# A change to a kernel

A Trainium2 kernel in raw Bass. Each change is traced through the code before it is run; then its result is given, and at the end why.

## The inputs

From the reference program:

~~~python
D_MODEL = 4096
BATCH = 1
SEQ = 256
DEPTH = 1
D_MIX = D_MODEL
MLSTM_WIDTH = D_MIX // 2
MLSTM_HEADS = 4
MLSTM_V_DIM = MLSTM_WIDTH // MLSTM_HEADS
MLSTM_QK_DIM = MLSTM_V_DIM // 2
MLSTM_QK_WIDTH = MLSTM_HEADS * MLSTM_QK_DIM
MLSTM_CHUNK = 64
CONV_WIDTH = 4
NSA_WIDTH = D_MIX - MLSTM_WIDTH
NSA_HEAD_DIM = 128
NSA_HEADS = NSA_WIDTH // NSA_HEAD_DIM
NSA_KV_GROUPS = 4
NSA_HPG = NSA_HEADS // NSA_KV_GROUPS
NSA_KV_WIDTH = NSA_KV_GROUPS * NSA_HEAD_DIM
CMP_BLOCK = 32
CMP_STRIDE = 16
SLC_BLOCK = 64
SLC_TOP_N = 16
WINDOW = 512
QUERY_BLOCK = 64
FORCE_BONUS = 1000.0
REL_BUCKETS = 32
REL_MAX_EXACT = REL_BUCKETS // 2
REL_MAX_DISTANCE = 1024
RMS_EPS = 1e-6
NEG_LOGIT = -1e30
SPLIT_SIZES = (
    MLSTM_QK_WIDTH, MLSTM_QK_WIDTH, MLSTM_WIDTH, MLSTM_WIDTH, MLSTM_WIDTH,
    MLSTM_HEADS, MLSTM_HEADS,
    NSA_WIDTH,
    NSA_KV_WIDTH, NSA_KV_WIDTH,
    NSA_KV_WIDTH, NSA_KV_WIDTH,
    NSA_KV_WIDTH, NSA_KV_WIDTH,
    3 * NSA_HEADS,
    NSA_WIDTH,
)
def setup_inputs(seed: int = 0) -> dict:
    key = jax.random.key(seed)
    ks = jax.random.split(key, 16)
    nrm = jax.random.normal
    f32 = jnp.float32
    return {
        "x": nrm(ks[0], (BATCH, SEQ, D_MODEL), f32),
        "norm_gain": 1.0 + 0.02 * nrm(ks[1], (D_MODEL,), f32),
        "w_in": nrm(ks[2], (D_MODEL, IN_COLS), f32) * D_MODEL ** -0.5,
        "w_conv": nrm(ks[3], (CONV_WIDTH, 2 * MLSTM_QK_WIDTH), f32) * CONV_WIDTH ** -0.5,
        "b_igate": 0.1 * nrm(ks[4], (MLSTM_HEADS,), f32),
        "b_fgate": 3.0 + 0.5 * nrm(ks[5], (MLSTM_HEADS,), f32),
        "mlstm_norm_gain": 1.0 + 0.02 * nrm(ks[6], (MLSTM_WIDTH,), f32),
        "cmp_k_pos": 0.1 * nrm(ks[7], (CMP_BLOCK, NSA_HEAD_DIM), f32),
        "cmp_k_w1": nrm(ks[8], (CMP_BLOCK, NSA_HEAD_DIM, NSA_HEAD_DIM), f32) * (CMP_BLOCK * NSA_HEAD_DIM) ** -0.5,
        "cmp_k_w2": nrm(ks[9], (NSA_HEAD_DIM, NSA_HEAD_DIM), f32) * NSA_HEAD_DIM ** -0.5,
        "cmp_v_pos": 0.1 * nrm(ks[10], (CMP_BLOCK, NSA_HEAD_DIM), f32),
        "cmp_v_w1": nrm(ks[11], (CMP_BLOCK, NSA_HEAD_DIM, NSA_HEAD_DIM), f32) * (CMP_BLOCK * NSA_HEAD_DIM) ** -0.5,
        "cmp_v_w2": nrm(ks[12], (NSA_HEAD_DIM, NSA_HEAD_DIM), f32) * NSA_HEAD_DIM ** -0.5,
        "rel_bias": 0.5 * nrm(ks[13], (REL_BUCKETS, NSA_HEADS), f32),
        "w_out": nrm(ks[14], (D_MIX, D_MODEL), f32) * D_MIX ** -0.5,
        "final_norm_gain": 1.0 + 0.02 * nrm(ks[15], (D_MODEL,), f32),
    }
def setup_inputs(seed=0):
    import zlib
    import numpy as np
    out = dict(_drawn_inputs(seed))
    spreads = {}
    factors = {'norm_gain': 3.787,
     'b_igate': 8.0,
     'mlstm_norm_gain': 7.184,
     'cmp_k_pos': 8.0,
     'cmp_k_w1': 2.716,
     'cmp_k_w2': 2.771,
     'cmp_v_pos': 5.289,
     'final_norm_gain': 2.826}
    for name, (base, spread) in spreads.items():
        noise = np.random.default_rng([zlib.crc32(name.encode()), seed]).standard_normal(out[name].shape)
        drawn = base * np.exp(spread * noise) if base else spread * noise
        out[name] = jnp.asarray(drawn.astype(out[name].dtype))
    for name, factor in factors.items():
        out[name] = (out[name] * factor).astype(out[name].dtype)
    return out
~~~

## The kernel

This version passes the check below. Parts that the changes do not touch are left out, as marked.

~~~python
import math
from contextlib import ExitStack
import numpy as np
import concourse.bass as bass
from concourse import mybir
F32 = mybir.dt.float32
F32R = mybir.dt.float32r
ALU = mybir.AluOpType
ACT = mybir.ActivationFunctionType
AX = mybir.AxisListType.X
P = 128
T = 256
TT = T // P
D = 4096
KT_IN = D // P
BW = 512
PAIRS = KT_IN // 2
RING = 4
LOADED = 32
LOOKAHEAD = 3
HEADS_M, QK_M, V_M = 4, 256, 512
GROUPS, HPG, DH = 4, 4, 128
# ... lines 23 to 26 left out
NEG = -1e30
C_MQ, C_MK, C_MV, C_MO, C_MZ = 0, 1024, 2048, 4096, 6144
# ... lines 29 to 34 left out
N_SMALL = N_IF + N_GATE
B_KV, B_Q0, B_NSA, B_MLSTM, B_OUT = 0, 6, 7, 15, 30
N_OUT = D // BW
SMALL_PAIRS, CMP_PAIRS = 4, 4
EXTRA = SMALL_PAIRS + 2 * CMP_PAIRS
SMALL_K = KT_IN // SMALL_PAIRS
# ... lines 41 to 60 left out
MIX_M = PAIRS // 2
TWOS = 3
SEVEN = tuple(range(6))
ORDER = (6, 7, 0, 8, 1, 9, 2, 10, 3, 11, 4, 12, 5, 13, 14, 15)
S1, S2, S3, S4 = range(4)
# ... lines 66 to 72 stand in the diff
EARLY_COLS = (("tri", P), ("fold", N_SMALL), ("pos", 2 * CMP_L), ("w2", 2 * P), ("b_if", N_IF))
CONST_COLS = (("ident", P), ("diag_mask", P), ("cmp_01", TT * N_CMP), ("gain_mix", KT_IN),
              ("conv", 16 * 4), ("bias_c", TT * N_CMP * HEADS_A))
UNIT_ORDER = [(hh, 1) for hh in range(HPG)] + [(hh, 0) for hh in range(HPG)]
BATCHES = ((1, (0, 1), 1), (1, (2, 3), 3), (0, (0, 1, 2, 3), 7))
# ... lines 78 to 80 left out
    return next(j for j, (_, _, last) in enumerate(BATCHES) if u <= last)
class Count:
    def __init__(self):
        self.base, self.n, self.i, self.per = 0, 0, None, 0
    def enter(self, i, per):
        self.base, self.n, self.i, self.per = self.base + self.n, 0, i, per
    def leave(self, turns):
        assert self.n == self.per, (self.n, self.per)
        self.base, self.n, self.i = self.base + self.per * turns, 0, None
# ... lines 90 to 94 left out
def hybrid_layer(nc, x, x_cols_first, w_all, final_norm_gain,
                 consts, early_consts, toe_bias, out):
    ctx = ExitStack()
    with ctx:
        def sb(name, cols, dt=F32, parts=P):
            return ctx.enter_context(nc.sbuf_tensor(name, [parts, cols], dt))
        def sem(name):
            return ctx.enter_context(nc.semaphore(name))
# ... lines 103 to 108 left out
        def bank(name):
            return ctx.enter_context(nc.psum_tensor(name, [P, 512], F32))
        g_sig = by_head("g_sig", N_GATE)
        align(4 * P)
        lhs_hi = sb("lhs_hi", KT_IN * T, F32R)[:, :].rearrange("p (k t) -> p k t", t=T)
# ... lines 114 to 123 left out
        lhs_lo = nc.alloc_sbuf_tensor_at("lhs_lo", [P, KT_IN * T], F32R, offset=lhs_lo_start)[
# ... lines 125 to 134 left out
        def at(name, kib, cols, dt=F32, parts=P):
            return nc.alloc_sbuf_tensor_at(name, [parts, cols], dt,
                                           offset=arena_start + int(kib * KIB))
# ... lines 138 to 144 stand in the diff
        def by_group(m):
# ... lines 146 to 148 left out
        Z = 33
        stage = at("stage", Z, TT * BW)[:, :].rearrange("p (a c) -> p a c", a=TT)
        ebuf = at("ebuf", Z + 4, TT * BW)[:, :].rearrange("p (a c) -> p a c", a=TT)
        gate_buf = at("gate_buf", Z + 8, TT * BW)[:, :].rearrange("p (a c) -> p a c", a=TT)
        toe = at("toe", Z + 12, HPG * T)
        v_split = at("v_split", Z + 16, 2 * 2 * TT * BW, F32R)[:, :].rearrange(
            "p (j s a c) -> p j s a c", s=2, j=2, a=TT)
        v_hi, v_lo = v_split[:, :, 0], v_split[:, :, 1]
# ... lines 157 to 162 left out
        hm = at("hm", Z + 12, TT * BW)[:, :].rearrange("p (a c) -> p a c", a=TT)
        m_wide = at("m_wide", Z + 32, 8 * P)[:, :].rearrange("p (i m) -> p i m", m=P)
        PADT = T + 3
        conv_in = at("conv_in", Z + 16, 4 * PADT)[:, :].rearrange("p (c t) -> p c t", t=PADT)
        qk = at("qk", Z + 20.25, 4 * T)[:, :].rearrange("p (c t) -> p c t", t=T)
        qk_sig = flat(ebuf).rearrange("p (c t) -> p c t", t=T)
        qk_hi, qk_lo = [at(n, Z + 24.25 + 4 * i, 4 * T, F32R)[:, :].rearrange(
            "p (c t) -> p c t", t=T) for i, n in enumerate(("qk_hi", "qk_lo"))]
        mv_hi, mv_lo = [at(n, Z + 32.25 + 4 * i, TT * BW, F32R)[:, :].rearrange(
            "p (a c) -> p a c", a=TT) for i, n in enumerate(("mv_hi", "mv_lo"))]
        neg_m = at("neg_m", Z + 40.25, HEADS_M * T)[:, :].rearrange("p (h t) -> p h t", t=T)
        neg_m_diag = at("neg_m_diag", Z + 44.25, HEADS_M * T)[:, :].rearrange(
            "p (h t) -> p h t", t=T)
# ... lines 176 to 184 stand in the diff
        t_raw = at("t_raw", Z + 40, 3 * BW)
# ... lines 186 to 188 left out
        kv_s_hi, kv_s_lo = forms("kv_s_hi", 0, F32R), forms("kv_s_lo", Z + 4, F32R)
        kv_t_hi, kv_t_lo = at("kv_t_hi", Z + 48.25, 4 * BW, F32R), at("kv_t_lo", Z + 32, 4 * BW, F32R)
# ... lines 191 to 196 stand in the diff
        gain_f = at("gain_f", Z, D)
# ... lines 198 to 213 left out
        ident, tri, diag_mask = const["ident"], const["tri"], const["diag_mask"]
# ... lines 215 to 221 left out
        rstd = sb("rstd", TT)
# ... lines 223 to 239 left out
        def small_parts(m, s):
# ... lines 241 to 247 stand in the diff
            return (own[0:2], own[2:4]), seven
# ... lines 249 to 255 stand in the diff
            return by[:, 0:GROUPS * NP16].rearrange("p (g n) -> p g n", n=NP16).unsqueeze(1
# ... lines 257 to 261 left out
        def transposed_tiles(u):
            _, t = UNIT_ORDER[u]
# ... lines 264 to 266 left out
        def in_batch(m, u):
            hh, _ = UNIT_ORDER[u]
# ... lines 269 to 283 left out
        pe_used = sem("pe_used")
        acc0_full = sem("acc0_full")
        acc0_free = sem("acc0_free")
        acc1_free = sem("acc1_free")
# ... lines 288 to 296 left out
        toe_in = sem("toe_in")
        tr_done = sem("tr_done")
# ... lines 299 to 301 left out
        v_split_lo = sem("v_split_lo")
# ... lines 303 to 321 left out
        conv_e = sem("conv_e")
        conv_r = sem("conv_r")
# ... lines 324 to 332 left out
        hm_done = sem("hm_done")
        mo_e = sem("mo_e")
        mo_r = sem("mo_r")
# ... lines 336 to 338 left out
        mz_e = sem("mz_e")
        mz_r = sem("mz_r")
        mz_done = sem("mz_done")
        ym_done = sem("ym_done")
# ... lines 343 to 348 left out
        kv_x_done = sem("kv_x_done")
# ... lines 350 to 356 stand in the diff
        t13_raw = sem("t13_raw")
# ... lines 358 to 363 left out
        t_used = sem("t_used")
        x1_copied = sem("x1_copied")
        two_sums_done = sem("two_sums_done")
        seven_free = sem("seven_free")
# ... lines 368 to 375 left out
        block = ctx.enter_context(nc.Block())
        Y_COLS = D // 4
        LAST = (N_OUT - 1) * BW
# ... lines 379 to 394 stand in the diff
            for slot, piece in entries:
                found.setdefault(slot, []).append(piece)
            return found
        @block.sync
        def _(sp):
            def slot_of(s, k=0, n=2):
                return w_raw[:, (2 * s + k) * BW:(2 * s + k + n) * BW]
            def fetch(q, s, cols=2 * BW):
                if not isinstance(q, int) or q >= RING:
                    sp.wait_ge(lo_done, q - RING + 1)
# ... lines 405 to 464 left out
        def _(pe):
# ... lines 466 to 486 left out
            def stream(b, parity, pieces=None, free=None):
                if free is None and (not isinstance(b, int) or b >= 2):
                    free = ((acc0_free, b - 1), (acc1_free, b - 1))
                for c in range(PAIRS):
                    for piece in (pieces or {}).get(c, ()):
                        piece()
                    pair(b, c, parity, free)
# ... lines 494 to 650 left out
            def window_key_block():
                pe.wait_ge(pre_dve, 10)
                transpose_stage(T_WK, 4)
            stream(3, 1, {2: [small_t], 3: [key_block], 5: [hidden_t], 9: [compressed, running_sum],
# ... lines 655 to 665 stand in the diff
                        toks = slice(t * P, (t + 1) * P)
                        last = passes(banks(p)[0][h][t][:, :],
# ... lines 668 to 686 stand in the diff
                def w_sum(i):
# ... lines 688 to 690 left out
                passes(own[0][0][:, :], x_tile(0, 1), w_tile(0, 1), False, False).then_inc(pe_used, 1)
# ... lines 692 to 695 left out
                passes(own[1][0][:, :], x_sum(S4), w_tile(1, 1), False, False).then_inc(pe_used, 1)
                pe.wait_ge(t24_lo, n + 1)
# ... lines 698 to 709 stand in the diff
            pe.wait_ge(pre_dve, 10)
            two(KV, ((kv_s_lo_done, 1),))
# ... lines 712 to 818 left out
            def head(h, blocks, last={}):
                pieces = head_pieces(h)
                pieces[2] = last
                for n in range(blocks):
                    stream(4 * h + B_MLSTM + n, 1 - n % 2, pieces.get(n))
            def mix_columns(c):
                if c == MIX_M:
# ... lines 826 to 841 stand in the diff
                    mix_columns(MIX_EARLY + c - MIX_LATE)
# ... lines 843 to 845 left out
            for p in range(TWOS):
                if p == 0:
                    pe.wait_ge(acc0_free, B_OUT)
                    pe.wait_ge(acc1_free, B_OUT)
# ... lines 850 to 867 left out
        def _(act):
            chain = Count()
            extra = 0
            def link(ins):
                chain.n += 1
                ins.then_inc(act_chain, 1)
                act.wait_ge(act_chain, chain.value())
# ... lines 875 to 878 left out
            def split(q, s, turn):
                if not isinstance(q, int) or q >= RING:
                    act.wait_ge(pe_used, q - RING + 1)
                act.wait_ge(w_loaded[s], turn)
                if isinstance(q, int) and q in SMALL_Q:
                    split_small(s)
                    return
                cols = slice(s * 2 * BW, (s + 1) * 2 * BW)
                act.activation(w_hi[:, cols], w_raw[:, cols], ACT.Copy).then_inc(hi_done, 1)
# ... lines 888 to 891 left out
            def take(b, parity, dst):
                act.wait_ge(acc0_full, b + 1)
                act.activation(dst, acc[parity][0][:, :], ACT.Copy,
                               scale=rstd[:, 0:1]).then_inc(acc0_free, 1)
            def stream(b, pieces=None, first=False):
                for c in range(PAIRS):
                    if not first:
                        slot(b, c)
                    for piece in (pieces or {}).get(c, ()):
                        piece()
                    if first:
                        slot(b, c)
# ... lines 904 to 909 left out
            def staged_values(b, dst):
                act.wait_ge(acc1_free, b + 1)
                act.wait_ge(acc0_free, b + 1)
                act.activation(dst, stage[:, :, :], ACT.Copy).then_inc(v_split_hi, 1)
# ... lines 914 to 1016 left out
            def copy_x1(p, dst):
                act.wait_ge(t_used, seven_before(p + 1, 0))
                act.activation(dst, banks(p)[1][P1][:, :], ACT.Copy).then_inc(x1_copied, 1)
            def kv_sums_hi(f):
                act.wait_ge(kv_s_raw_done, SUM_ORDER.index(f) + 1)
                act.activation(kv_s_hi[:, f], kv_s_raw[:, f], ACT.Copy).then_inc(kv_s_hi_done, 1)
            stream(3, {3: [lambda: transposed(T_SK, lambda i: k_hi[:, 0, 2 * i:2 * i + 2, NP16:])],
                       4: [small_exponentials], 6: [hidden_exponentials], 9: [compressed_hi],
                       7: [lambda: kv_sums_hi(SUM_ORDER[0])], 8: [lambda: kv_sums_hi(SUM_ORDER[1])],
                       10: [lambda: kv_sums_hi(SUM_ORDER[2])], 11: [lambda: kv_sums_hi(SUM_ORDER[3])],
# ... lines 1027 to 1056 stand in the diff
                def exponentials(u):
# ... lines 1058 to 1065 left out
                def weights_hi(u):
                    hh, _ = UNIT_ORDER[u]
# ... lines 1068 to 1123 left out
            def head_pieces(h):
# ... lines 1125 to 1141 left out
                def qk_hi_part():
                    act.wait_ge(qk_done, h + 1)
                    act.activation(qk_hi[:, :, :], qk[:, :, :], ACT.Copy).then_inc(qk_hi_done, 1)
                def sw_hi_part():
                    act.wait_ge(sw_done, h + 1)
                    act.activation(sw_hi[:, :], sw[:, :], ACT.Copy).then_inc(sw_hi_done, 1)
                def output_gate():
                    act.wait_ge(acc1_free, b + 2)
                    act.wait_ge(acc0_free, b + 2)
                    act.activation(ebuf[:, :, :], stage[:, :, :], ACT.Exp, scale=-1.0
                                   ).then_inc(mo_e, 1)
                def squares():
                    act.wait_ge(ho_done, h + 1)
                    for t in range(TT):
# ... lines 1156 to 1161 stand in the diff
                                     (1, lambda: staged_values(b, mv_hi[:, :, :]))),
                        2: piece_map((1, output_gate), (7, squares))}
            def silu_gate(h):
                act.wait_ge(hr_done, h + 1)
                act.wait_ge(acc1_free, 4 * h + (B_MLSTM + 3))
                act.wait_ge(acc0_free, 4 * h + (B_MLSTM + 3))
                act.activation(ebuf[:, :, :], stage[:, :, :], ACT.Exp, scale=-1.0
                               ).then_inc(mz_e, 1)
            def head(h, blocks, last={}, before={}):
                b, pieces = 4 * h + B_MLSTM, head_pieces(h)
# ... lines 1172 to 1177 left out
                for n in range(blocks):
                    stream(b + n, pieces.get(n))
# ... lines 1180 to 1187 stand in the diff
            head(HEADS_M - 1, 3, {c + 2: [lambda c=c: mix_hi(c)] for c in range(MIX_EARLY)},
                 {SUMS + i: [lambda f=f: input_sums_hi(f)] for i, f in enumerate(SUM_ORDER)})
            x_cols = x[0].rearrange("(a p) d -> p a d", p=P)
            def fetch_residual(n, i):
                act.dma_start(xres[:, i], x_cols[:, :, bass.ds(n * BW, BW)]).then_inc(xr_in[i], 16)
# ... lines 1193 to 1195 left out
            def squares(n):
# ... lines 1197 to 1255 left out
        def _(dve):
            chain = Count()
            extra = 0
            def link(ins):
                chain.n += 1
                ins.then_inc(dve_chain, 1)
                dve.wait_ge(dve_chain, chain.value())
# ... lines 1263 to 1267 left out
            def lo(q, s):
                dve.wait_ge(hi_done, q + 1)
                if isinstance(q, int) and q in SMALL_Q:
                    lo_small(s)
                    return
                cols = slice(s * 2 * BW, (s + 1) * 2 * BW)
                dve.tensor_tensor(w_lo[:, cols], w_raw[:, cols], w_hi[:, cols].bitcast(F32),
                                  ALU.subtract).then_inc(lo_done, 1)
# ... lines 1276 to 1278 left out
            def take(b, parity, dst):
                dve.wait_ge(pe_used, b * PAIRS + (PAIRS + extra))
                dve.tensor_scalar(dst, acc[parity][1][:, :], rstd[:, 1:2], None,
                                  ALU.mult).then_inc(acc1_free, 1)
            def stream(b, pieces=None, first=False):
                for c in range(PAIRS):
                    if not first:
                        slot(b, c)
                    for piece in (pieces or {}).get(c, ()):
                        piece()
                    if first:
                        slot(b, c)
# ... lines 1291 to 1298 left out
            def two(m, lead):
                return (lambda i: lead(m[0])[:, 2 * i:2 * i + 2, 0:T],
                        lambda i: lead(m[1])[:, 2 * i:2 * i + 2, 0:T])
            def staged_values(event, hi, dst):
                dve.wait_ge(v_split_hi, event + 1)
                dve.tensor_tensor(dst, stage[:, :, :], hi.bitcast(F32), ALU.subtract
                                  ).then_inc(v_split_lo, 1)
            def sigmoid(ready, buf, done, slots, each=False):
                flat_buf = flat(buf)
                def piece(i):
                    if i == 0:
                        dve.wait_ge(*ready)
                        link(dve.tensor_scalar(flat_buf, flat_buf, 1.0, None, ALU.add))
                    part = flat_buf[:, i * 256:(i + 1) * 256]
                    last = dve.reciprocal(part, part)
                    if i == 3 or each:
                        last.then_inc(done, 1)
                return [(n, lambda i=i: piece(i)) for i, n in enumerate(slots)]
# ... lines 1317 to 1449 left out
            def stabiliser():
                dve.wait_ge(pre_pe, 5)
                m = bx[:, 8:16].rearrange("p (a h) -> p a h", a=TT)
                dve.tensor_scalar(m_neg.rearrange("p h a -> p a h"), m, -1.0, None, ALU.mult)
# ... lines 1454 to 1460 stand in the diff
                            S4: (a12, raw[:, S2], ALU.subtract)}[f]
                if f in (S2, S4):
                    dve.wait_ge(done, SUM_ORDER.index({S2: S1, S4: S2}[f]) + 1)
                dve.tensor_tensor(raw[:, f], a, b, op).then_inc(done, 1)
            def kv_input(c):
                if c == 0:
                    dve.wait_ge(ht_lo, PAIRS)
                pair = slice(2 * c, 2 * c + 2)
                dve.tensor_tensor(kv_x[:, pair, :], lhs_hi[:, pair, :].bitcast(F32),
                                  lhs_lo[:, pair, :].bitcast(F32), ALU.add).then_inc(kv_x_done, 1)
# ... lines 1471 to 1498 left out
            def lo_seven(p, j):
# ... lines 1500 to 1523 left out
                dve.tensor_tensor(sum_lo[:, 0:2 * BW], sum_raw[:, 0:2 * BW],
                                  sum_hi[:, 0:2 * BW].bitcast(F32), ALU.subtract).then_inc(t13_lo, 1)
# ... lines 1526 to 1531 left out
                dve.wait_ge(t24_hi, n + 1)
# ... lines 1533 to 1569 stand in the diff
            take(B_Q0, 0, stage[:, 1, :])
            def group_pieces(g):
                def logits(u):
# ... lines 1573 to 1575 left out
                    if u == 0:
                        dve.wait_ge(toe_in, g * 16 + 16)
# ... lines 1578 to 1657 left out
            def head_pieces(h):
                b = 4 * h + B_MLSTM
                def conv_inputs():
                    dve.wait_ge(tr_hi, h + (T_MQK + 1))
                    link(dve.tensor_copy(conv_in[:, 2:4, 3:PADT], tiles(bx[:, :])))
                    dve.memset(spare[:, 2:3], 0.0).then_inc(tr_lo, 1)
                def conv(j):
                    for c in range(4):
                        w = conv_w[:, bass.ds(h * 8 + ((c // 2) * 8 + c % 2) * 4 + j, 1)]
# ... lines 1667 to 1677 left out
                def qk_lo_part():
# ... lines 1679 to 1690 left out
                def normalise(t):
# ... lines 1692 to 1701 left out
                    if t == 1:
                        last.then_inc(hm_done, 1)
                def output_gate():
                    dve.wait_ge(hm_done, h + 1)
# ... lines 1706 to 1711 stand in the diff
                                     (14, qk_lo_part)),
                        1: piece_map((0, scores),
                                     (1, lambda: staged_values(h + 2, mv_hi[:, :, :],
                                                               mv_lo[:, :, :])),
                                     (2, scores_lo),
# ... lines 1717 to 1728 stand in the diff
            def head(h, blocks, last={}, before={}):
                b, pieces = 4 * h + B_MLSTM, head_pieces(h)
# ... lines 1731 to 1736 left out
                for n in range(blocks):
# ... lines 1738 to 1747 stand in the diff
                    dve.wait_ge(az_free, GROUPS + 1)
                tile_sum(f, mix_t, s_raw, s_raw_done)
            def input_sum_lo(f):
                dve.wait_ge(s_hi_done, SUM_ORDER.index(f) + 1)
# ... lines 1752 to 1754 left out
            sums = {SUMS - 2 + i: [lambda f=f: input_sum(f)] for i, f in enumerate(SUM_ORDER)}
# ... lines 1756 to 1865 left out
        def _(pool):
            chain = Count()
            def link(ins):
                chain.n += 1
                ins.then_inc(pool_chain, 1)
                pool.wait_ge(pool_chain, chain.value())
# ... lines 1872 to 1894 left out
            def head(h):
                pool.wait_ge(conv_r, h + 1)
                pool.tensor_tensor(qk[:, :, :], qk[:, :, :], qk_sig, ALU.mult
                                   ).then_inc(qk_done, 1)
                pool.wait_ge(ssm_done, h + 1)
                link(pool.tensor_tensor(hr[:, :], ssm[:, :], eps_m[:, :], ALU.add))
                link(pool.tensor_tensor(hr[:, :], hr[:, :], inv_m[:, :], ALU.mult))
                pool.tensor_tensor(hr[:, :], hr[:, :], m_half[:, :], ALU.pow).then_inc(hr_done, 1)
                pool.wait_ge(mz_r, h + 1)
                pool.tensor_tensor(gate_buf[:, :, :], stage[:, :, :], ebuf[:, :, :], ALU.mult
                                   ).then_inc(mz_done, 1)
# ... lines 1906 to 1910 left out
            for t in range(TT):
                pool.wait_ge(ssf_sum, t + 1)
# ... lines 1913 to 1919 stand in the diff
    nf = np.maximum(n, exact).astype(np.float32)
# ... lines 1921 to 1923 left out
def constants(mlstm_norm_gain, cmp_k_pos, cmp_v_pos, w_conv, cmp_k_w2, cmp_v_w2, b_igate, b_fgate,
# ... lines 1925 to 1932 left out
    found = dict(
        ident=np.eye(P, dtype=np.float32), tri=tri,
# ... lines 1935 to 1940 left out
        conv=w_conv.reshape(4, 16, P).transpose(2, 1, 0).reshape(P, 64),
# ... lines 1942 to 1949 left out
    toe = np.where((dist >= 0)[:, :, None], rel_bias[buckets(dist)], np.float32(NEG))
    return toe.transpose(0, 2, 1).reshape(P, HEADS_A * T).astype(np.float32)
def weight_stream(w_in, w_out, cmp_k_w1, cmp_v_w1):
    def block(w, col, order=range(PAIRS)):
        pairs = w[:, col].reshape(PAIRS, 2, P, BW).transpose(0, 2, 1, 3).reshape(PAIRS, P, 2 * BW)
        return [pairs[c] for c in order]
    def run(start):
        return np.arange(start, start + BW)
# ... lines 1958 to 1969 left out
    pairs = kv[0] + kv[1]
# ... lines 1971 to 1975 left out
    for g in range(GROUPS):
        pairs += block(w_in, run(C_AZ + g * BW))
        if g < GROUPS - 1:
# ... lines 1979 to 1986 stand in the diff
    pairs += outs[0]
# ... lines 1988 to 2009 left out
        toe_bias=key_bias(rel_bias))
# ... lines 2011 to 2021 left out
~~~

## The check

Each version is built for the chip and then run in the instruction-level simulator with its race detector on. The run must end, and the outputs must be finite and agree with the reference within bounds. A version can fail by a data race, a semaphore race, a deadlock, NaN or inf, wrong values, a read of memory that it has not written, or a refusal by the build. The simulator fills memory that was never written with NaN and refuses most reads of bytes that still belong to an earlier tile.

## Change 1, to the kernel above

~~~diff
--- before.py
+++ after.py
@@ -66,7 +66,11 @@
 SUM_ORDER, SUMS = (S1, S3, S2, S4), 10
 P1, P5, P6, P7 = range(4)
 TWO_STEPS = 2 * PAIRS
-KV = -1
+KV, M1, M2 = -3, -2, -1
+SEVEN_M = (0, 1)
+ORDER_M = (2, 3, 4, 0, 5, 6, 7, 8, 9, 1, 10, 11, 12, 13, 14, 15)
+def quads(p):
+    return (SEVEN_M, ORDER_M) if p in (M1, M2) else (SEVEN, ORDER)
 GAINS = 8
 WARM = 8
 XT_CHUNKS = ((0, 2), (2, 4), (4, 6), (6, 8), (8, 12), (12, 16), (16, 20), (20, 24), (24, 28), (28, 32))
@@ -138,7 +142,7 @@
         wide = at("wide", 0, TT * D)
         x_nat = wide[:, :].rearrange("p (a d) -> p a d", a=TT)
         mix_t = wide[:, 0:D].rearrange("p (k t) -> p k t", t=T)
-        mix_m = wide[:, D:2 * D].rearrange("p (a c) -> p a c", a=TT)
+        mix_m = wide[:, D:2 * D].rearrange("p (h a c) -> p h a c", h=HEADS_M, a=TT)
         res = x_nat
         cin = [[at(f"cmp_{kind}_{part}", (2 * i + j) * 5.5, CIN, F32R)[:, :]
                 for j, part in enumerate(("hi", "lo"))] for i, kind in enumerate("kv")]
@@ -176,9 +180,8 @@
         wexp = at("wexp", Z + 48.25, 384)
         sw = at("sw", Z + 49.75, 384)
         sw_hi, sw_lo = [at(n, Z + 51.25 + 1.5 * i, 384, F32R) for i, n in enumerate(("sw_hi", "sw_lo"))]
-        def forms(name, kib, dt):
-            return at(name, kib, 4 * len(SEVEN) * P, dt)[:, :].rearrange(
-                "p (f c t) -> p f c t", f=4, t=P)
+        def forms(name, kib, dt, n=len(SEVEN)):
+            return at(name, kib, 4 * n * P, dt)[:, :].rearrange("p (f c t) -> p f c t", f=4, t=P)
         t_hi, t_lo = [at(n, Z + 8 * i, 4 * BW, F32R) for i, n in enumerate(("t_hi", "t_lo"))]
         s_hi, s_lo = [forms(n, Z + 16 + 12 * i, F32R) for i, n in enumerate(("s_hi", "s_lo"))]
         s_raw = forms("s_raw", Z + 40, F32)
@@ -191,6 +194,13 @@
         kv_t_raw = at("kv_t_raw", Z + 24, 3 * BW)
         kv_shared = [[at("kv_00", Z + 30, BW), at("kv_01", Z + 42, BW)],
                      [at("kv_10", Z + 40, BW), at("kv_11", Z + 24, BW)]]
+        m_s_hi, m_s_lo = [forms(n, 24 + 4 * i, F32R, len(SEVEN_M)) for i, n in enumerate(("m_s_hi", "m_s_lo"))]
+        m_x = at("m_x", Z + 16, 2 * len(SEVEN_M) * T)[:, :].rearrange("p (k t) -> p k t", t=T)
+        m_s_raw = forms("m_s_raw", Z + 20, F32, len(SEVEN_M))
+        m_t_hi, m_t_lo = [at(n, Z + 24 + 8 * i, 4 * BW, F32R) for i, n in enumerate(("m_t_hi", "m_t_lo"))]
+        m_t_raw = at("m_t_raw", Z + 16, 3 * BW)
+        m_shared = [[at("m_00", Z + 22, BW), at("m_01", Z + 16, BW)],
+                    [at("m_10", Z + 32, BW), at("m_11", Z + 34, BW)]]
         two_sums = at("two_sums", Z + 42, 2 * BW)
         xres = at("xres", Z + 46, 2 * TT * BW)[:, :].rearrange("p (n a c) -> p n a c", n=2, a=TT)
         squared = at("squared", Z + 54, BW)
@@ -241,7 +251,7 @@
             return m[:, s * 2 * BW:s * 2 * BW + SMALL_K * 2 * N_SMALL].rearrange(
                 "p (k j n) -> p k j n", j=2, n=N_SMALL)
         def banks(p):
-            if p == KV:
+            if p < 0:
                 return ([by, bz], acc[1]), [acc[0][0], acc[0][1], bx, bv]
             a, b = [acc[0][0], acc[0][1], bx, bv], [acc[1][0], acc[1][1], by, bz]
             own, seven = (b, a) if p % 2 == 0 else (a, b)
@@ -249,7 +259,11 @@
         def two_tiles(p):
             if p == KV:
                 return kv_s_hi, kv_s_lo, kv_t_hi, kv_t_lo, kv_t_raw
+            if p < 0:
+                return m_s_hi, m_s_lo, m_t_hi, m_t_lo, m_t_raw
             return s_hi, s_lo, t_hi, t_lo, t_raw
+        def shared_tiles(p):
+            return kv_shared if p == KV else m_shared
         def halves(t):
             return t[:, 0:512].rearrange("p (b s) -> p b s", b=2)
         def compressed_keys():
@@ -350,7 +364,11 @@
         kv_s_raw_done = sem("kv_s_raw_done")
         kv_s_hi_done = sem("kv_s_hi_done")
         kv_s_lo_done = sem("kv_s_lo_done")
-        kv_own_done = sem("kv_own_done")
+        early_own_done = sem("early_own_done")
+        m_x_done = sem("m_x_done")
+        m_s_raw_done = sem("m_s_raw_done")
+        m_s_hi_done = sem("m_s_hi_done")
+        m_s_lo_done = sem("m_s_lo_done")
         s_raw_done = sem("s_raw_done")
         s_hi_done = sem("s_hi_done")
         s_lo_done = sem("s_lo_done")
@@ -379,16 +397,16 @@
         XC = 512
         TWO0 = (B_OUT + 1) * PAIRS + EXTRA
         LAST0 = TWO0 + TWOS * TWO_STEPS
-        B_TWO = 4
-        KV0 = B_TWO * PAIRS + EXTRA
+        B_TWO = {KV: 4, M1: B_MLSTM + 3, M2: B_MLSTM + 7}
         def two_start(p):
-            return KV0 if p == KV else TWO0 + p * TWO_STEPS
+            return B_TWO[p] * PAIRS + EXTRA if p < 0 else TWO0 + p * TWO_STEPS
         def two_step(r):
             p, r = divmod(r, TWO_STEPS)
             j, h = divmod(r, 2)
             return p, j, h, ORDER[j] in SEVEN
         def seven_before(p, j):
-            return (p - KV) * len(SEVEN) + sum(c in SEVEN for c in ORDER[:j])
+            chosen, order = quads(p)
+            return sum(len(quads(e)[0]) for e in range(KV, p)) + sum(c in chosen for c in order[:j])
         T_CK, T_CV, T_SK, T_WK, T_AQ, T_MQK = 0, 1, 2, 3, 4, 8
         def piece_map(*entries):
             found = {}
@@ -655,11 +673,11 @@
                           12: [a_rows], 14: [m_columns]})
             def eight(p, j, h):
                 q = two_start(p) + 2 * j + h
-                s, c = q % RING, ORDER[j]
+                s, c = q % RING, quads(p)[1][j]
                 pe.wait_ge(lo_done, q + 1)
                 for t in range(TT):
-                    if (p, j, h) == (KV, 0, 1):
-                        pe.wait_ge((acc0_free, acc1_free)[t], B_TWO)
+                    if p < 0 and (j, h) == (0, 1):
+                        pe.wait_ge((acc0_free, acc1_free)[t], B_TWO[p])
                     for k in range(2):
                         kk = 2 * c + k
                         cols = slice((2 * s + k) * BW, (2 * s + k + 1) * BW)
@@ -668,19 +686,20 @@
                                       (lhs_hi[:, kk, toks], lhs_lo[:, kk, toks]),
                                       (w_hi[:, cols], w_lo[:, cols]), j == 0 and k == 0,
                                       j == PAIRS - 1 and k == 1)
-                    if p == KV and j == PAIRS - 1 and t == 0:
+                    if p < 0 and j == PAIRS - 1 and t == 0:
                         last.then_inc(acc0_full, 1)
                 last.then_inc(pe_used, 1)
             def seven(p, j):
                 q = two_start(p) + 2 * j
-                s, c, n = q % RING, ORDER[j], seven_before(p, j)
+                chosen, order = quads(p)
+                s, c, n = q % RING, order[j], seven_before(p, j)
                 own, shared = banks(p)
                 first, final = n == seven_before(p, 0), n + 1 == seven_before(p + 1, 0)
                 sum_hi, sum_lo, weights_hi, weights_lo, _ = two_tiles(p)
                 def x_tile(t, k):
                     return [m[:, 2 * c + k, t * P:(t + 1) * P] for m in (lhs_hi, lhs_lo)]
                 def x_sum(f):
-                    return [m[:, f, SEVEN.index(c), :] for m in (sum_hi, sum_lo)]
+                    return [m[:, f, chosen.index(c), :] for m in (sum_hi, sum_lo)]
                 def w_tile(h, k):
                     cols = slice((2 * (s + h) + k) * BW, (2 * (s + h) + k + 1) * BW)
                     return w_hi[:, cols], w_lo[:, cols]
@@ -698,12 +717,13 @@
                 passes(own[0][1][:, :], x_tile(1, 1), w_sum(2), False, False)
                 passes(shared[P6][:, :], x_sum(S2), w_sum(3), first, final).then_inc(t_used, 1)
             def two(p, free):
+                chosen, order = quads(p)
                 for j in range(PAIRS):
-                    if ORDER[j] not in SEVEN:
+                    if order[j] not in chosen:
                         eight(p, j, 0)
                         eight(p, j, 1)
                         continue
-                    if ORDER[j] == SEVEN[0]:
+                    if order[j] == chosen[0]:
                         for sem_, value in free:
                             pe.wait_ge(sem_, value)
                     seven(p, j)
@@ -826,16 +846,23 @@
                     pe.wait_ge(hm_done, HEADS_M)
                 else:
                     pe.wait_ge(ht_lo, PAIRS + c - 1)
-                col = (c - MIX_M) * 2 * P
-                pe.wait_ge(ym_done, (c - MIX_M) // 2 + 1)
+                h, col = divmod((c - MIX_M) * 2 * P, BW)
+                pe.wait_ge(ym_done, h + 1)
                 for k in range(2):
                     for t in range(TT):
                         last = pe.transpose((by, bz)[c % 2][:, k * T + t * P:k * T + (t + 1) * P],
-                                            mix_m[:, t, col + k * P:col + (k + 1) * P], ident)
+                                            mix_m[:, h, t, col + k * P:col + (k + 1) * P], ident)
                 last.then_inc(ht_ready, 1)
             spread_m()
-            with pe.Fori(0, HEADS_M - 1) as h:
-                head(h, 4)
+            head(0, 3)
+            for p, h in ((M1, 1), (M2, 2)):
+                pe.wait_ge(hm_done, h)
+                two(p, ((m_s_lo_done, 1),))
+                pieces, b = head_pieces(h), B_TWO[p]
+                (queries,), (scores,), (numerator,) = pieces[0][1], pieces[1][0], pieces[1][4]
+                stream(b + 2, 0, {3: [queries]}, 2 * ((seven_free, p - KV + 1),))
+                stream(b + 3, 1, {2: [scores], 6: [numerator]})
+            stream(4 * HEADS_M + B_MLSTM - 5, 0)
             head(HEADS_M - 1, 3, {c + 2: [lambda c=c: mix_columns(c)] for c in range(MIX_M, MIX_EARLY)})
             for c in range(PAIRS):
                 if MIX_LATE <= c < MIX_LATE + PAIRS - MIX_EARLY:
@@ -1027,30 +1054,34 @@
                        15: [e_neg_m_exp]})
             act.wait_ge(tr_done, T_SK + 1)
             take(3, 1, stage[:, 0, :])
+            def early_two(p, pieces):
+                chosen, order = quads(p)
+                for r in range(LOOKAHEAD, TWO_STEPS + LOOKAHEAD):
+                    q, (j, h) = two_start(p) + r, divmod(r, 2)
+                    if r >= TWO_STEPS or order[j] not in chosen:
+                        split(q, q % RING, LOADED * (q // RING + 1))
+                    elif h == 0:
+                        split_seven(p, j)
+                    for piece in pieces.get(r, ()):
+                        piece()
+                    if r == 29:
+                        copy_x1(p, shared_tiles(p)[0][0][:, :])
+            def early_take(p, h, free):
+                act.wait_ge(early_own_done, 2 * (p - KV) + h + 1)
+                act.wait_ge(*free)
+                for t in range(TT):
+                    act.activation(stage[:, t, :], shared_tiles(p)[h][t][:, :], ACT.Copy,
+                                   scale=rstd[:, t:t + 1]).then_inc((acc0_free, acc1_free)[t], 1)
+            def first_toe():
+                act.wait_ge(t_used, seven_before(M1, 0))
+                act.dma_start(toe[:, :], toe_bias[:, 0:HPG * T]).then_inc(toe_in, 16)
             act.wait_ge(kv_s_lo_done, 1)
-            for r in range(LOOKAHEAD, TWO_STEPS + LOOKAHEAD):
-                q, (_, j, h, few) = KV0 + r, two_step(r)
-                if r >= TWO_STEPS or not few:
-                    split(q, q % RING, LOADED * (q // RING + 1))
-                elif h == 0:
-                    split_seven(KV, j)
-                if r == LOOKAHEAD + 1:
-                    staged_values(B_TWO - 1, v_hi[:, 0])
-                elif r == 29:
-                    copy_x1(KV, kv_shared[0][0][:, :])
-                    act.dma_start(toe[:, :], toe_bias[:, 0:HPG * T]).then_inc(toe_in, 16)
-            def kv_take(h):
-                act.wait_ge(kv_own_done, h + 1)
-                if h:
-                    act.wait_ge(tr_done, T_WK + 1)
-                else:
-                    act.wait_ge(v_split_lo, 1)
-                for t in range(TT):
-                    act.activation(stage[:, t, :], kv_shared[h][t][:, :], ACT.Copy,
-                                   scale=rstd[:, t:t + 1]).then_inc((acc0_free, acc1_free)[t], 1)
-            stream(B_Q0, {1: [lambda: kv_take(0)],
+            early_two(KV, {LOOKAHEAD + 1: [lambda: staged_values(B_TWO[KV] - 1, v_hi[:, 0])],
+                           30: [first_toe]})
+            stream(B_Q0, {1: [lambda: early_take(KV, 0, (v_split_lo, 1))],
                           4: [lambda: transposed(T_WK, lambda i: k_hi[:, 1, 2 * i:2 * i + 2, NP16:])],
-                          5: [lambda: kv_take(1)], 6: [lambda: staged_values(B_TWO + 1, v_hi[:, 1])]})
+                          5: [lambda: early_take(KV, 1, (tr_done, T_WK + 1))],
+                          6: [lambda: staged_values(B_TWO[KV] + 1, v_hi[:, 1])]})
             act.wait_ge(v_split_lo, 2)
             take(B_Q0, 0, stage[:, 0, :])
             def group_pieces(g, last):
@@ -1156,6 +1187,14 @@
                         last = act.activation(ebuf[:, t, :], hm[:, t, :], ACT.Square,
                                               accum_out=ssm[:, t:t + 1])
                     last.then_inc(ssm_done, 1)
+                if h in (1, 2):
+                    p = (M1, M2)[h - 1]
+                    return {1: piece_map((1, lambda: early_take(p, 0, (mz_done, h))),
+                                         (4, conv_inputs),
+                                         (5, lambda: early_take(p, 1, (tr_done, h + (T_MQK + 1)))),
+                                         (6, lambda: staged_values(b, mv_hi[:, :, :])),
+                                         (9, conv_exp), (11, decay), (15, qk_hi_part)),
+                            2: piece_map((1, output_gate), (3, sw_hi_part), (12, squares))}
                 return {0: piece_map((2, conv_inputs), (7, conv_exp), (9, decay),
                                      (13, qk_hi_part)),
                         1: piece_map((1, sw_hi_part),
@@ -1180,8 +1219,21 @@
                     if stage_free[n] is not None:
                         act.wait_ge(*stage_free[n])
                     take(b + n, 1 - n % 2, stage[:, 0, :])
-            with act.Fori(0, HEADS_M - 1) as h:
-                head(h, 4)
+            def m_sums_hi(f):
+                act.wait_ge(m_s_raw_done, SUM_ORDER.index(f) + 1)
+                act.activation(m_s_hi[:, f], m_s_raw[:, f], ACT.Copy).then_inc(m_s_hi_done, 1)
+            head(0, 3, {12 + i // 2: [lambda f=f: m_sums_hi(f) for f in SUM_ORDER[i:i + 2]] for i in (0, 2)})
+            for p, h in ((M1, 1), (M2, 2)):
+                early_two(p, {4: [lambda: silu_gate(h - 1)]})
+                pieces, b = head_pieces(h), B_TWO[p]
+                stream(b + 2, pieces[1])
+                act.wait_ge(v_split_lo, h + 3)
+                take(b + 2, 0, stage[:, 0, :])
+                stream(b + 3, pieces[2])
+                take(b + 3, 1, stage[:, 0, :])
+            stream(B_MLSTM + 11, {1: [lambda: silu_gate(2)]})
+            act.wait_ge(mz_done, 3)
+            take(B_MLSTM + 11, 0, stage[:, 0, :])
             def input_sums_hi(f):
                 act.wait_ge(s_raw_done, SUM_ORDER.index(f) + 1)
                 act.activation(s_hi[:, f], s_raw[:, f], ACT.Copy).then_inc(s_hi_done, 1)
@@ -1454,7 +1506,7 @@
                 dve.tensor_tensor(e_neg_m[:, :, :], f_cum[:, :, :], m, ALU.add
                                   ).then_inc(pre_dve, 1)
             def tile_sum(f, rows, raw, done):
-                tiles_of = rows[:, 0:2 * len(SEVEN), :].rearrange("p (c k) (t q) -> p c k t q", k=2, t=2)
+                tiles_of = rows[:, 0:2 * raw.shape[2], :].rearrange("p (c k) (t q) -> p c k t q", k=2, t=2)
                 a11, a12, a21, a22 = [tiles_of[:, :, k, t, :] for t in range(TT) for k in range(2)]
                 a, b, op = {S1: (a21, a22, ALU.add), S3: (a11, a21, ALU.subtract),
                             S2: (raw[:, S1], a11, ALU.subtract),
@@ -1533,37 +1585,40 @@
                 dve.tensor_tensor(sum_lo[:, 2 * BW:].rearrange("p (i c) -> p i c", i=2), sums[:, 0:3:2, :],
                                   sum_hi[:, 2 * BW:].bitcast(F32).rearrange("p (i c) -> p i c", i=2),
                                   ALU.subtract).then_inc(t24_lo, 1)
-            def kv_shared_sums(part):
-                (p1, u), (w, v) = (kv_shared[0][0], kv_shared[1][0]), (kv_shared[0][1], kv_shared[1][1])
-                x = banks(KV)[1]
+            def early_shared_sums(p, part):
+                (first, w), (u, v) = shared_tiles(p)
+                x, n = banks(p)[1], 3 * (p - KV)
                 if part == 0:
-                    dve.wait_ge(x1_copied, 1)
+                    dve.wait_ge(x1_copied, p - KV + 1)
                 else:
-                    dve.wait_ge(two_sums_done, part)
-                dst, a, b, done = ((u, x[P6], p1, two_sums_done), (w, x[P7], u, two_sums_done),
+                    dve.wait_ge(two_sums_done, n + part)
+                dst, a, b, done = ((u, x[P6], first, two_sums_done), (w, x[P7], u, two_sums_done),
                                    (v, x[P5], w, two_sums_done), (u, x[P5], u, seven_free))[part]
                 dve.tensor_tensor(dst[:, :], a[:, :], b[:, :], ALU.add).then_inc(done, 1)
-            def kv_own_sums(h):
-                dve.wait_ge(seven_free, 1)
-                dve.wait_ge(pe_used, KV0 + TWO_STEPS - 1 + h)
+            def early_own_sums(p, h):
+                dve.wait_ge(seven_free, p - KV + 1)
+                dve.wait_ge(pe_used, two_start(p) + TWO_STEPS - 1 + h)
                 for t in range(TT):
-                    m = kv_shared[h][t][:, :]
-                    last = dve.tensor_tensor(m, banks(KV)[0][h][t][:, :], m, ALU.add)
-                last.then_inc(kv_own_done, 1)
+                    m = shared_tiles(p)[h][t][:, :]
+                    last = dve.tensor_tensor(m, banks(p)[0][h][t][:, :], m, ALU.add)
+                last.then_inc(early_own_done, 1)
+            def early_two(p, pieces):
+                chosen, order = quads(p)
+                for r in range(LOOKAHEAD, TWO_STEPS + LOOKAHEAD):
+                    q, (j, h) = two_start(p) + r, divmod(r, 2)
+                    if 30 <= r < 34:
+                        early_shared_sums(p, r - 30)
+                    elif r == 34:
+                        early_own_sums(p, 0)
+                    if r >= TWO_STEPS or order[j] not in chosen:
+                        lo(q, q % RING)
+                    elif h == 0:
+                        lo_seven(p, j)
+                    for piece in pieces.get(r, ()):
+                        piece()
             dve.wait_ge(kv_s_lo_done, 1)
-            for r in range(LOOKAHEAD, TWO_STEPS + LOOKAHEAD):
-                q, (_, j, h, few) = KV0 + r, two_step(r)
-                if 30 <= r < 34:
-                    kv_shared_sums(r - 30)
-                elif r == 34:
-                    kv_own_sums(0)
-                if r >= TWO_STEPS or not few:
-                    lo(q, q % RING)
-                elif h == 0:
-                    lo_seven(KV, j)
-                if r == LOOKAHEAD + 1:
-                    staged_values(0, v_hi[:, 0], v_lo[:, 0])
-            stream(B_Q0, {0: [lambda: kv_own_sums(1)],
+            early_two(KV, {LOOKAHEAD + 1: [lambda: staged_values(0, v_hi[:, 0], v_lo[:, 0])]})
+            stream(B_Q0, {0: [lambda: early_own_sums(KV, 1)],
                           4: [lambda: transposed(T_WK, *two((k_hi, k_lo), lambda m: m[:, 1, :, NP16:]))],
                           6: [lambda: staged_values(1, v_hi[:, 1], v_lo[:, 1])]})
             dve.wait_ge(v_split_lo, 2)
@@ -1706,6 +1761,17 @@
                     dve.wait_ge(mo_r, h + 1)
                     dve.tensor_tensor(hm[:, :, :], hm[:, :, :], ebuf[:, :, :],
                                       ALU.mult).then_inc(ho_done, 1)
+                if h in (1, 2):
+                    p = (M1, M2)[h - 1]
+                    return {1: piece_map((0, lambda: early_own_sums(p, 1)), (4, conv_inputs),
+                                         *[(5 + j, lambda j=j: conv(j)) for j in range(4)],
+                                         (6, lambda: staged_values(h + 2, mv_hi[:, :, :],
+                                                                   mv_lo[:, :, :])),
+                                         *sigmoid((conv_e, h + 1), qk_sig, conv_r, (10, 11, 12, 13))),
+                            2: piece_map((0, qk_lo_part), (2, scores), (4, scores_lo),
+                                         *sigmoid((mo_e, h + 1), ebuf, mo_r, (3, 5, 6, 7)),
+                                         (8, lambda: normalise(0)), (9, lambda: normalise(1)),
+                                         (10, output_gate))}
                 return {0: piece_map((2, conv_inputs), *[(3 + j, lambda j=j: conv(j))
                                                          for j in range(4)],
                                      *sigmoid((conv_e, h + 1), qk_sig, conv_r, (8, 9, 10, 11)),
@@ -1717,12 +1783,12 @@
                                      (6, lambda: normalise(0)), (7, lambda: normalise(1))),
                         2: piece_map(*sigmoid((mo_e, h + 1), ebuf, mo_r, (2, 3, 4, 5)),
                                      (6, output_gate))}
-            def silu_gate(h):
-                return sigmoid((mz_e, h + 1), ebuf, mz_r, (2, 3, 4, 5))
+            def silu_gate(h, slots=(2, 3, 4, 5)):
+                return sigmoid((mz_e, h + 1), ebuf, mz_r, slots)
             def head_output(h):
                 dve.wait_ge(mz_done, h + 1)
                 for t in range(TT):
-                    last = dve.scalar_tensor_tensor(mix_m[:, t, bass.ds(h * BW, BW)], hm[:, t, :],
+                    last = dve.scalar_tensor_tensor(mix_m[:, h, t, :], hm[:, t, :],
                                                     hr[:, t:t + 1], gate_buf[:, t, :],
                                                     ALU.mult, ALU.mult)
                 last.then_inc(ym_done, 1)
@@ -1738,10 +1804,38 @@
                     stream(b + n, pieces.get(n))
                     dve.wait_ge(*stage_free[n])
                     take(b + n, 1 - n % 2, stage[:, 1, :])
-            with dve.Fori(0, HEADS_M - 1) as h:
-                chain.enter(h, HEAD_LINKS)
-                head(h, 4)
-            chain.leave(HEADS_M - 1)
+            def m_input(c):
+                pair = slice(2 * c, 2 * c + 2)
+                dve.tensor_tensor(m_x[:, pair, :], lhs_hi[:, pair, :].bitcast(F32),
+                                  lhs_lo[:, pair, :].bitcast(F32), ALU.add).then_inc(m_x_done, 1)
+            def m_sum(f):
+                dve.wait_ge(m_x_done, len(SEVEN_M))
+                tile_sum(f, m_x, m_s_raw, m_s_raw_done)
+            def m_sum_lo(f):
+                dve.wait_ge(m_s_hi_done, SUM_ORDER.index(f) + 1)
+                last = dve.tensor_tensor(m_s_lo[:, f], m_s_raw[:, f], m_s_hi[:, f].bitcast(F32),
+                                         ALU.subtract)
+                if f == SUM_ORDER[-1]:
+                    last.then_inc(m_s_lo_done, 1)
+            sums = {8: [lambda: m_input(0)], 9: [lambda: m_input(1)]}
+            for i in (0, 2):
+                sums[10 + i // 2] = [lambda f=f: m_sum(f) for f in SUM_ORDER[i:i + 2]]
+                sums[13 + i // 2] = [lambda f=f: m_sum_lo(f) for f in SUM_ORDER[i:i + 2]]
+            head(0, 3, sums)
+            dve.wait_ge(m_s_lo_done, 1)
+            for p, h in ((M1, 1), (M2, 2)):
+                early_two(p, piece_map(*silu_gate(h - 1, (11, 12, 14, 16)),
+                                       (22, lambda: head_output(h - 1))))
+                pieces, b = head_pieces(h), B_TWO[p]
+                stream(b + 2, pieces[1])
+                dve.wait_ge(v_split_lo, h + 3)
+                take(b + 2, 0, stage[:, 1, :])
+                stream(b + 3, pieces[2])
+                dve.wait_ge(mo_e, h + 1)
+                take(b + 3, 1, stage[:, 1, :])
+            stream(B_MLSTM + 11, piece_map(*silu_gate(2), (8, lambda: head_output(2))))
+            dve.wait_ge(mz_done, 3)
+            take(B_MLSTM + 11, 0, stage[:, 1, :])
             def input_sum(f):
                 if f == S1:
                     dve.wait_ge(num_ready, HEADS_M)
@@ -1913,7 +2007,6 @@
                 rsqrt_mean(fr[:, t:t + 1], ss[:, t:t + 1], D, m_half[:, t:t + 1]
                            ).then_inc(fr_done, 1)
 GROUP_LINKS = 3 * UNITS + 1
-HEAD_LINKS = 1 + 3 + 1 + 4 + 1 + 1
 def buckets(dist):
     n = np.maximum(dist, 0)
     exact = BUCKETS // 2
@@ -1979,8 +2072,12 @@
             pairs += block(w_in, run(C_AQ + (g + 1) * BW))
     for h in range(HEADS_M):
         q_k = np.concatenate([start + h * QK_M + np.arange(QK_M) for start in (C_MQ, C_MK)])
-        pairs += block(w_in, q_k)
-        for col in (C_MV, C_MO, C_MZ):
+        both = block(w_in, q_k), block(w_in, run(C_MV + h * BW))
+        if h in (1, 2):
+            pairs += [m[c] for c in ORDER_M for m in both]
+        else:
+            pairs += both[0] + both[1]
+        for col in (C_MO, C_MZ):
             pairs += block(w_in, run(col + h * BW))
     outs = [block(w_out, run(n * BW), [(c + PAIRS // 2) % PAIRS for c in range(PAIRS)])
             for n in range(N_OUT)]
~~~

### Trace

1. The hunks, in order:
   - Constants: `KV, M1, M2 = -3, -2, -1`, `SEVEN_M`, `ORDER_M`, `quads`.
   - `mix_m` becomes head-major.
   - `forms` takes a count.
   - New SBUF names: `m_s_hi/lo`, `m_x`, `m_s_raw`, `m_t_hi/lo`, `m_t_raw`, `m_shared`.
   - `banks`, `two_tiles` and `shared_tiles` cover p<0.
   - Semaphores: one renamed, four added.
   - `two_start` and `seven_before` are rewritten.
   - PE: `eight`, `seven`, `two`, `mix_columns`, and the head loop unrolled.
   - ACT: `early_two`, `early_take`, the toe DMA at 30, pieces for heads 1 and 2, the unrolled loop.
   - DVE: `tile_sum` width, shared and own sums, pieces, `head_output`, the unrolled loop.
   - `HEAD_LINKS` is removed and the weight order interleaved.

2. Block numbers. Head 0 takes blocks 15 (v), 16 (o), 17 (z). M1 covers 18 and 19, the qk and v of head 1. Blocks 20 and 21 follow, M2 is 22 and 23, then 24 and 25, then 26 (qk of head 3), and `head(3, 3)` begins at 27. `two_start(M1)` is 18*16+12 = 300 and `two_start(M2)` is 364, both multiples of 4. `[m[c] for c in ORDER_M for m in both]` delivers q = start+2j+h. The weights and the consumers agree.

3. Strassen order. `ORDER_M` starts 2, 3, 4, so the prefetched r = 0..2 are plain pairs. Chosen columns are j=3 (r=6) and j=9 (r=18), and the last, column 15, is plain. `seven_before` gives KV 0..6, M1 6..8, M2 8..10, and main pass 0 starts at 10. The start flags come from j=0 in the own banks and from the first seven in the shared ones. This count is consistent.

4. Can PSUM be overwritten early? Own banks are `by,bz` and `acc[1]`. PE waits `hm_done` ≥ 1 before M1. At (0,1) it waits `acc0_free`, then `acc1_free`, ≥ 18, so block 17 has left `acc[1]`. After M1, block 20 writes `acc[0]` after `seven_free` ≥ 2, which follows the reads of P6, P7 and P5. P1 was copied before `x1_copied` ≥ 2. Queries at slot 3 reuse `bx` after the same wait. Block 21 waits both frees ≥ 20, and those follow `early_own_sums(p, 1)`. Closed.

5. Semaphore counts. `early_own_done` reaches 1,2 then 3,4 then 5,6, matching `2 * (p - KV) + h + 1`. `two_sums_done` gains 3 per early pass, matching `n = 3 * (p - KV)`. `acc1_free` changes between DVE and ACT: ACT's early take follows DVE's `early_own_done`, and DVE's next take follows `v_split_hi`, issued after ACT's takes. The hidden main-pass waits on these counters cannot be counted here.

6. Is there a cycle? DVE r=30 waits for ACT's r=29 copy. That needs `t_used` from j=9, whose weights DVE handled at r=18. DVE r=34 waits `pe_used` ≥ 331, with lo already issued through r=33. In block 20, ACT slot 1 takes own 0, PE slot 3 transposes, ACT and DVE slot 4 copy, ACT slot 5 takes own 1, and both split at slot 6. In block 21, ACT slot 3 needs DVE slot 2, and DVE slot 8 needs PE slot 6. Every wait points backwards. No deadlock appears.

7. Who owns the bytes at 16–32 KiB? Head-major `mix_m` puts heads 0 to 3 at 16, 20, 24 and 28 KiB, and `m_s_hi/lo` use 24–32. `head_output(0)` and `(1)` run during M1 and M2 and write 16–24. Head 2's output runs after M2 and overwrites a dead `m_s_hi`. That overlap closes.

8. Scratch above Z. `hm` ends at Z+16 and `neg_m` begins at Z+40.25, so both survive. `m_t_hi/lo` (Z+24..40) cover the previous head's q/k and v splits. PE's last read of those precedes `hm_done`, and ACT reaches them only after `squares` waits `ho_done`. `m_10` at Z+32..34 meets the tail of `qk_lo`, but DVE writes `qk_lo` in block 21, after ACT's own-1 take. No race there.

9. `conv_in` is at Z+16, 4*259 floats, 4144 bytes. It now shares bytes with `m_x` (Z+16..20), `m_t_raw` (Z+16..22), `m_01` (Z+16..18) and, in its last 48 bytes, `m_s_raw` (Z+20..24). Its live data columns 3..258 are rewritten for every head. Are columns 0..2 rewritten too? `PADT = T + 3` with four taps makes them the causal zeros. DVE's `conv_inputs` writes `conv_in[:, 2:4, 3:PADT]` and then memsets only `spare[:, 2:3]`. Columns 0..2 are not touched.

10. Could another per-head line restore them? Pool's `head(h)` is complete and touches no `conv_in`. The removed `HEAD_LINKS = 1 + 3 + 1 + 4 + 1 + 1` fits one input copy, three conv links, one conv sigmoid, four in normalise and two further sigmoids, leaving none for a pad memset before the taps. In the old kernel no printed name used in the MLSTM loop other than `conv_in` touched Z+16..20.05, so one clearing before the loop sufficed. ACT's `conv_inputs` and the body of `conv` are left out, so a clearing there is not excluded by print.

11. Effect if the pads are set once. In head 0, `m_input(0)` and `m_input(1)` at slots 8 and 9 of block 17 overwrite the pads with input values. M1 then leaves `m_01` at Z+16..18 and weight sums after it. Head 1's conv for tokens 0..2 in the q channels (rows at byte 0 and 1036) adds unscaled projection sums instead of zero. Heads 2 and 3 inherit the same kind of residue. All these bytes were written and are finite, and ACT's takes precede the conv through the transposes, so neither a race nor an unwritten read results. Bad q and k at tokens 0..2 also enter the keys that later tokens read.

12. Remaining places. `raw.shape[2]` is 6 or 2 as needed. The toe DMA still waits `t_used` ≥ 6. DVE's `chain` continues with plain integers after the loop is gone. New operands are fp32 or fp32r in SBUF, with at most one PSUM input per DVE instruction, as the Trainium skill's PSUM page requires.

13. Ordering, banks and counts close where visible. The weak place is the zero padding of `conv_in`, newly overlaid by the early-pass scratch with no printed line that clears it again. The forecast is finite wrong values in heads 1 to 3, held with moderate confidence because two relevant bodies are left out.

Verdict before the run: it gives wrong values (chance of passing: 42 in 100).

### Result

The version read memory that it had not written, or went out of bounds.

~~~text
RuntimeError: Attempt to read data for sbuf tensor conv_in_73 (id: 46) accessed memory that's potentially conflicting with
  - m_01_111 (line 140, 
~~~

## Trying a fix

Step 9 found this. The refused read is of `conv_in_73` (id 46); `m_01_111`, allocated at line 140, overlays its first 2048 bytes, including pads at bytes 0 and 1036. The cut message shows no further overlap. Heads 1 and 2 need all four pads cleared after `early_take`.

~~~diff
--- before.py
+++ after.py
@@ -1715,4 +1715,6 @@
                 def conv_inputs():
                     dve.wait_ge(tr_hi, h + (T_MQK + 1))
+                    if h in (1, 2):
+                        link(dve.memset(conv_in[:, :, 0:3], 0.0))
                     link(dve.tensor_copy(conv_in[:, 2:4, 3:PADT], tiles(bx[:, :])))
                     dve.memset(spare[:, 2:3], 0.0).then_inc(tr_lo, 1)
~~~

The clear follows the `tr_hi` wait, hence ACT's last read of `m_01`, and its link completes before the taps. It touches only columns 0..2, apart from both engines' copies. Head 3 has no early pass before it and likely keeps head 2's zeros. The extra chain links fall outside any counted loop. The main risk is a later ownership or ordering fault that this stop hid, especially in left-out bodies. Chance of passing: 77 in 100.

The patched version passed the check.

The pass confirms that clearing the pads for heads 1 and 2 ends the refusal, and that head 3 needs no clear; the patched version was not run on a chip. It cures the fault and keeps the whole overlay, at the price of two linked DVE memsets. That `tr_hi` follows ACT's take, and where ACT's copy lands, are guesses at ACT's left-out `conv_inputs`.

## Why change 1 failed

The rule is the check's own: most reads of bytes that still belong to another tile are refused. Before change 1 no printed name used in the head loop shared the pads' bytes, so zeros set once could last. The line that sets them is left out; that it does not run again for each head is inferred from the printed lines, and the refusal together with the pass bears it out. By the code, a chip would be harmed too (not run): leftover sums would replace the causal zeros for tokens 0 to 2, silently.

The trace in hindsight. Steps 9 and 10 reached the cause. Step 11 went wrong with "neither a race nor an unwritten read results". It assumed that bytes which were written and are finite can be read under any name. The stated check refuses most reads of bytes that still belong to another tile, and it stops there before any output is compared. The numerical effect in step 11 describes an unguarded run, not the checker's first failure. Step 13 and the verdict carry the same mistake into their forecast of finite wrong values.

The placement in step 11 holds: `m_01` reaches the pads of rows 0 and 1 only, and the pads of rows 2 and 3 lie under `m_t_raw`. The counts recomputed here agree: 300 and 364 for the starts, 6, 8 and 10 for `seven_before`, 331 for `pe_used`, and 11 for `HEAD_LINKS`. The patched version passed with this one line of clearing added under its condition, so no second fault showed.

To carry over. When new scratch is overlaid on a buffer whose padding is set once and whose data is rewritten each turn, check who rewrites the padding under its own name before the next read. Under this check, most reads of finite leftovers from another tile count as refused reads, not as wrong values.
